# A change to a kernel

A Trainium2 kernel in Tile for eight cores. Each change is traced through the code before it is run; then its result is given, and at the end why.

## The inputs

From the reference program:

~~~python
D_MODEL = 1024
BATCH = 1
SEQ = 1024
DEPTH = 1
GRID_W = 64
CTX_LEN = 256
NA_HEADS = 8
NA_DH = 64
NA_W = NA_HEADS * NA_DH
NA_KH = 8
NA_KW = 16
GDN_HEADS = 4
GDN_DK = 128
GDN_DV = 128
GDN_W = GDN_HEADS * GDN_DV
GDN_QKV_W = 2 * GDN_HEADS * GDN_DK + GDN_W
GDN_CHUNK = 64
CONV_K = 5
ROPE_AXIS_DIM = GDN_DK // 2
ROPE_BASE = 10000.0
EPS = 1e-6
MIX_W = NA_W + GDN_W
IN_WIDTHS = (NA_W, NA_W, NA_W, NA_W, GDN_QKV_W, GDN_W, 2 * GDN_HEADS, 2 * GDN_HEADS)
IN_DIM = sum(IN_WIDTHS)
IN_SPLITS = tuple(int(s) for s in np.cumsum(IN_WIDTHS)[:-1])
kernel_name = 'hybrid_natten_gdn_diffusion_block'
_drawn_inputs = setup_float32
def setup_float32(seed: int = 0) -> dict:
    key = jax.random.key(0)
    ks = jax.random.split(key, 16)
    f32 = jnp.float32
    nrm = lambda kk, shape, s: jax.random.normal(kk, shape, f32) * s
    x = nrm(ks[0], (BATCH, SEQ, D_MODEL), 1.0)
    c = nrm(ks[1], (BATCH, D_MODEL), 1.0)
    ctx = nrm(ks[2], (BATCH, CTX_LEN, D_MODEL), 1.0)
    c_ctx = nrm(ks[3], (D_MODEL,), 1.0)
    w_ada = nrm(ks[4], (DEPTH, D_MODEL, 3 * D_MODEL), 0.5 * D_MODEL ** -0.5)
    b_ada = nrm(ks[5], (DEPTH, 3 * D_MODEL), 0.01)
    g_pre = 1.0 + nrm(ks[6], (DEPTH, D_MODEL), 0.02)
    g_post = 1.0 + nrm(ks[7], (DEPTH, D_MODEL), 0.02)
    w_in = nrm(ks[8], (DEPTH, D_MODEL, IN_DIM), D_MODEL ** -0.5)
    conv_w = nrm(ks[9], (DEPTH, CONV_K, GDN_QKV_W), CONV_K ** -0.5)
    rpb = nrm(ks[10], (DEPTH, NA_HEADS, 2 * NA_KH - 1, 2 * NA_KW - 1), 0.1)
    A_log = jnp.log(jax.random.uniform(ks[11], (DEPTH, 2, GDN_HEADS), f32, 1.0, 16.0))
    dt = jnp.exp(jax.random.uniform(ks[12], (DEPTH, 2, GDN_HEADS), f32,
                                    math.log(1e-3), math.log(1e-1)))
    dt_bias = dt + jnp.log(-jnp.expm1(-dt))
    gdn_norm_w = 1.0 + nrm(ks[13], (DEPTH, GDN_DV), 0.02)
    w_out = nrm(ks[14], (DEPTH, MIX_W, D_MODEL), MIX_W ** -0.5)
    return {'x': x, 'c': c, 'ctx': ctx, 'c_ctx': c_ctx, 'w_ada': w_ada, 'b_ada': b_ada,
            'g_pre': g_pre, 'g_post': g_post, 'w_in': w_in, 'conv_w': conv_w, 'rpb': rpb,
            'A_log': A_log, 'dt_bias': dt_bias, 'gdn_norm_w': gdn_norm_w, 'w_out': w_out}
def setup_float32(seed=0):
    import zlib
    import numpy as np
    out = dict(_drawn_inputs(seed))
    spreads = {}
    factors = {'b_ada': 4.821, 'g_pre': 6.551, 'g_post': 8.0, 'rpb': 8.0, 'gdn_norm_w': 8.0}
    for name, (base, spread) in spreads.items():
        noise = np.random.default_rng([zlib.crc32(name.encode()), seed]).standard_normal(out[name].shape)
        drawn = base * np.exp(spread * noise) if base else spread * noise
        out[name] = jnp.asarray(drawn.astype(out[name].dtype))
    for name, factor in factors.items():
        out[name] = (out[name] * factor).astype(out[name].dtype)
    return out
def setup_inputs():
    return {k: jnp.asarray(v).astype(jnp.bfloat16) for k, v in setup_float32(0).items()}
~~~

## The kernel

This version passes the check below. Parts that the changes do not touch are left out, as marked.

~~~python
import numpy as np
import ml_dtypes
from concourse import mybir
import concourse.bass as bass
from concourse.libnrt import get_dma_mask_from_physical, logical_to_physical_core_id
from concourse.kernels.custom_comms.mesh import (
    tile_mesh_allgather_device,
    tile_mesh_alltoall_device,
)
AF = mybir.ActivationFunctionType
ALU = mybir.AluOpType
AX = mybir.AxisListType
BF = mybir.dt.bfloat16
HF = mybir.dt.float16
F32 = mybir.dt.float32
NEG = -1.0e30
G8 = [list(range(8))]
KSET = [(0, 4), (0, 4), (0, 5), (1, 6), (2, 7), (3, 8), (4, 8), (4, 8)]
LEVELS = [1, 2, 4, 8, 16, 32, 64]
def input_shard_spec():
    a8 = ("core_a", "core_b", "hbm")
    return {"w_ada": (None, None, a8), "x": (None, a8, None), "ctx": (None, a8, None)}
def _bf(a):
    return np.ascontiguousarray(np.asarray(a, np.float32).astype(ml_dtypes.bfloat16))
def _hf(a):
    return np.ascontiguousarray(np.asarray(a, np.float32).astype(np.float16))
def _mkap(ap, dims):
    from concourse.ap import AP
    return AP(tensor=ap.tensor, offset=ap.offset, ap=dims)
def _peers(arm):
    base = arm.logical - arm.logical % 8
    def to(r):
        ph = logical_to_physical_core_id(base + r, arm.node_id_4)
        return ph % 8, get_dma_mask_from_physical(int(arm) % 128, ph)
    return arm.logical % 8, to
def _arrivals(arm):
    base = arm.logical - arm.logical % 8
    me = int(arm) % 128
    return sum(bin(get_dma_mask_from_physical(logical_to_physical_core_id(base + q, arm.node_id_4), me)).count("1") for q in range(8))
def _tables():
# ... lines 41 to 53 left out
    C = np.concatenate([np.cos(ar), np.cos(ar), np.cos(ac), np.cos(ac)], 1)
    S = np.concatenate([-np.sin(ar), np.sin(ar), -np.sin(ac), np.sin(ac)], 1)
# ... lines 56 to 69 left out
    lm = np.zeros((128, 7, 64), np.float32)
    for l, b in enumerate(LEVELS):
        nb = np.arange(64) // b
        lm[:, l, :] = -1.0 * ((j[:, None] // b) == (2 * nb[None, :] + 1))
# ... lines 74 to 80 left out
    for bi, (dl, mk) in enumerate(deltas):
# ... lines 82 to 88 left out
        nm[:, bi, :] = np.where(ok, 0.0, -NEG)
    t["nmask"] = _bf(nm)
    return t
def kernel(tc, ins, outs):
    nc = tc.nc
    out = outs[0]
    T = _tables()
    D = {k: nc.inline_tensor(v, name="tb_" + k) for k, v in T.items()}
    sy = nc.sync
    from contextlib import ExitStack
    with ExitStack() as es:
# ... lines 100 to 102 left out
        dp = es.enter_context(tc.tile_pool(name="dp", bufs=1, space=bass.MemoryType.DRAM))
        tmp = es.enter_context(tc.sbuf_pool(name="tmp", bufs=1))
        def bank(dt=F32, name="b"):
            return ps.tile([128, 512 if dt == F32 else 1024], dt, name=name, tag="b")
        def t_(shape, dt=HF, name=None, tag=None):
            return sb.tile(shape, dt, name=name, tag=tag or name)
# ... lines 109 to 132 left out
        ch = t_([128, 704], name="ch")
        ident, rev = ch[:, 0:128], ch[:, 128:256]
        lmask = ch[:, 256:704].rearrange("p (l c) -> p l c", l=7)
        pid = sy.partition_id()
# ... lines 137 to 151 left out
        def ldg(s):
            sy.dma_start(out=wg[:, :, s, :], in_=wv[:, :, bass.ds(hd * 128 + (2048 + 512 * s), 128)])
# ... lines 154 to 172 left out
        scr = dp.tile([1, 640], BF, name="scr")
        Brev = t_([128, 14, 64], BF, name="Brev")
        sel = t_([42, 1280], name="sel")
        nmask = t_([128, 12, 128], BF, name="nmask")
        def warm(n, rhs):
            wm = bank(F32, "wm")
            w = rhs.shape[-1]
            for _ in range(n):
                last = nc.tensor.matmul(wm[:, 0:w], identb, rhs, start=True, stop=True)
            return last
# ... lines 183 to 187 left out
        def pt_(shape, name, dt=F32):
            return sb.tile(shape, dt, name=name)
        junk = tmp.tile([128, 1024], BF, name="junk", tag="junk", bufs=2)
        junk2 = tmp.tile([128, 1024], BF, name="junkb", tag="junk", bufs=2)
# ... lines 192 to 196 left out
        def rstd(r_, c_, n_):
            nc.vector.tensor_tensor(out=r_[:], in0=ss[0:n_, c_:c_ + 1], in1=ss[0:n_, c_ + 1:c_ + 2], op=ALU.add)
            nc.vector.tensor_scalar(out=r_[:], in0=r_[:], scalar1=1.0 / 1024, scalar2=1e-6, op0=ALU.mult, op1=ALU.add)
            return nc.gpsimd.tensor_tensor(out=r_[:], in0=r_[:], in1=nhalf[0:n_, 0:1], op=ALU.pow)
# ... lines 201 to 210 left out
        pX = [ps2.tile([128, 1024], F32, name=f"pX{i}", tag="na") for i in range(2)]
        def px_(k):
            return pX[k // 2 % 2][:, (k // 4 * 2 + k % 2) * 128:(k // 4 * 2 + k % 2) * 128 + 128]
# ... lines 214 to 223 left out
        def send_h(cc, h):
            return cc.remote_dma_broadcast_einops(hT[h][:].rearrange("p r k c -> p r (k c)"), hs[h][:].rearrange("p k c -> p (k c)"),
                                                  remote_sem=cc.sems[h], repeat="R p f -> S p R f")
# ... lines 227 to 251 left out
        ldg(2)
        Xm = [t_([128, 7, 5, 128], name=f"Xm{g}") for g in range(2)]
        wtm = t_([128, 8, 208], BF, name="wtm")
        sy.dma_start(out=alog[:, 0:1], in_=ins["A_log"][0].rearrange("d h -> (d h)")[bass.ds(dr * 4 + hd, 1)].partition_broadcast(128))
# ... lines 256 to 289 left out
        nc.vector.tensor_tensor(out=madd[:], in0=mall[:].rearrange("p r (j v) -> p (r j) v", v=2),
                                in1=pvs[:, 16:40].unsqueeze(2).to_broadcast([128, 24, 2]), op=ALU.add)
        Gm = t_([128, 8, 2], F32, name="Gm")
        nc.vector.scalar_tensor_tensor(out=Gm[:], in0=madd[:, 8:16, :], scalar=1.0, in1=pvs[:, 40:48].unsqueeze(2).to_broadcast([128, 8, 2]),
                                       op0=ALU.add, op1=ALU.mult)
        shb = t_([128, 8], name="shb")
        nc.vector.tensor_copy(out=shb[:], in_=madd[:, 0:8, 0])
        wgs = t_([128, 8, 3, 128], name="wgs")
        def scaled(dst, src, k, eng):
            if eng == "v":
                return nc.vector.tensor_scalar(out=dst, in0=src, scalar1=Gm[:, k, 0:1], scalar2=None, op0=ALU.mult)
            if eng == "p":
                return nc.gpsimd.tensor_scalar(out=dst, in0=src, scalar1=Gm[:, k, 0:1], scalar2=None, op0=ALU.mult)
            return nc.scalar.activation(out=dst, in_=src, func=AF.Identity, scale=Gm[:, k, 0:1])
        for k in range(8):
            scaled(wgs[:, k, 0:2], wg[:, k, 0:2], k, "vva"[k % 3])
        hct = t_([128, 8, 32], F32, name="hct")
        nc.vector.tensor_tensor(out=hct[:], in0=pC[:, 0:256].rearrange("p (k c) -> p k c", k=8), in1=Gm[:, :, 1:2].to_broadcast([128, 8, 32]), op=ALU.mult)
        hsd = nc.vector.tensor_tensor(out=hsc[:], in0=hct[:], in1=madd[:, 0:8, 1:2].to_broadcast([128, 8, 32]), op=ALU.add)
        with tc.issue_after(rscp.ins):
            for g in range(2):
                xmz = nc.gpsimd.memset(Xm[g][:, 0], 0.0)
        with tc.issue_after(xmz.ins):
            incs += [send_h(cc, h) for h in (1, 2, 3)]
# ... lines 314 to 324 left out
        with tc.issue_after(trig.ins):
            nc.gpsimd.memset(ch[0:1, 0:1], 0.0)
            nc.gpsimd.memset(wtm[0:1, :, 192:193], 0.0)
            for w_ in (ropet, wtm, wqk, tri, gnw, wout, nmask, sel):
                nc.gpsimd.memset(w_[(slice(0, 1),) + (slice(None),) + (slice(0, 1),) * (len(w_.shape) - 2)], 0.0)
            nc.gpsimd.dma_start(out=scr[:, :], in_=zpad[:])
# ... lines 331 to 344 left out
        def rev_rp(aft):
            with tc.issue_after(aft.ins):
                nc.gpsimd.tensor_copy(out=rp[:, 1, :], in_=_mkap(rv, [list(rv.ap[0]), [-1, 31]]))
        sy.dma_start(out=sel[:], in_=D["sel"][:, :])
        sy.dma_start(out=nmask[:], in_=D["nmask"][:, :, :])
        wd = t_([128, 15, 128], name="wd")
        es2 = ExitStack()
# ... lines 352 to 369 left out
        DT = [t_([128, 5, 128], name=f"DT{g}") for g in range(2)]
        lm5 = t_([128, 7, 5, 64], name="lm5")
        offd = t_([128, 128], name="offd")
        AU = [t_([128, 5, 128], name=f"AU{g}") for g in range(2)]
        def inits(aft):
            with tc.issue_after(aft.ins):
                for g in range(2):
                    nc.gpsimd.tensor_copy(out=Dm[g][:], in_=ident.unsqueeze(1).to_broadcast([128, 5, 128]))
                    nc.gpsimd.tensor_copy(out=DT[g][:], in_=ident.unsqueeze(1).to_broadcast([128, 5, 128]))
                for g in range(2):
                    pass
                nc.gpsimd.tensor_scalar(out=offd[:], in0=ident, scalar1=-1.0, scalar2=1.0, op0=ALU.mult, op1=ALU.add)
                for l in range(7):
                    nc.gpsimd.tensor_copy(out=lm5[:, l], in_=lmask[:, l:l + 1, :].to_broadcast([128, 5, 64]))
        O = t_([128, 14, 128], name="O")
        R = t_([128, 14, 128], name="R")
        OFF = (0, 4, 9)
        def chunk(s, n, d):
            if n < 2:
                return (O, R)[n][:, OFF[s] + 4, :]
            a = (n - 2) % 4
            return (O if n < 6 else R)[:, bass.ds(d * (3 - 2 * a) + a + OFF[s], 1), :].rearrange("p a b -> p (a b)")
        def QN(n, d):
            return chunk(0, n, d)
        ec = [0]
        def evac(out, in_):
            if ec[0] % 2 == 0:
                nc.scalar.copy(out=out, in_=in_)
            else:
                nc.vector.tensor_copy(out=out, in_=in_)
            ec[0] += 1
        def hx(k, lo, n):
            return hT[k // 2][:, lo:lo + n, k % 2, :]
        pbs = pt_([128, 3, 4], "pbs")
        def shift_rows(dst, w_, n):
            for k in range(8):
                nc.tensor.matmul(dst, w_(k), shb[:, k:k + 1].to_broadcast([128, n]), start=k == 0, stop=k == 7)
        def proj_own():
            pb = bank(F32, "pb")
            pj = {s: bank(F32, f"pj{s}") for s in (1, 0, 2)}
            for s in range(2):
                shift_rows(pb[:, 4 * s:4 * s + 4], lambda k: wg[:, k, s, :], 4)
            warm(2, cb[:])
            pjl = [None]
            def pj_(k, sl):
                for s in sl:
                    pjl[0] = nc.tensor.matmul(pj[s][:].rearrange("p (a b) -> p a b", b=128), wgs[:, k, s, :], hT[k // 2][:, bass.ds(dr_t * 4, 4), k % 2, :], start=k == 0, stop=k == 7)
            for k in range(2):
                pj_(k, (1, 0))
            with tc.issue_after(pjl[0].ins):
                shift_rows(pb[:, 8:12], lambda k: wg[:, k, 2, :], 4)
            for k in range(2):
                pj_(k, (2,))
# ... lines 423 to 433 left out
        def proj_c():
            pj = bank(F32, "pj")
            for s in (1, 2):
                for k in range(8):
                    nc.tensor.matmul(pj[:, (s - 1) * 132:s * 132], wg[:, k, s, :], hc[:, k, bass.ds(dr_t * 128, 132)], start=k == 0, stop=k == 7)
            return nc.vector.tensor_copy(out=rawc[:], in_=pj[:, 0:264].rearrange("p (s c) -> p s c", s=2))
        def conv(s):
            pc = bank(F32, "pc")
            for a in (1, 2, 0, 3):
                for tap in range(5):
                    nc.tensor.matmul(pc[:, a * 128:(a + 1) * 128], rawx[:, s, a * 128 + tap:a * 128 + tap + 128], wd[:, s * 5 + tap, :], start=tap == 0, stop=tap == 4)
            nc.scalar.activation(out=O[:, OFF[s]:OFF[s] + 4, :], in_=pc[:].rearrange("p (a b) -> p a b", b=128), func=AF.Silu)
        def conv_c():
            pc = bank(F32, "pcc")
            for s in (1, 2):
                for tap in range(5):
                    nc.tensor.matmul(pc[:, (s - 1) * 128:s * 128], rawc[:, s - 1, tap:tap + 128], wd[:, s * 5 + tap, :], start=tap == 0, stop=tap == 4)
            return nc.scalar.activation(out=O[:, 8:14:5, :], in_=pc[:, 0:256].rearrange("p (a b) -> p a b", b=128), func=AF.Silu)
        Bq = t_([128, 12, 128], BF, name="Bq")
        def Bn(h):
            d0, n = ((0, 4), (4, 3), (1, 5))[h]
            v = Brev[:, 2 * d0, 63:64]
            return _mkap(v, [list(v.ap[0]), [128, n], [64, 2], [-1, 64]])
        zs = t_([128, 8, 128], name="zs")
        def tokproj(n):
            pz = bank(F32, "pz")
            w = 64 if n < 2 else 192
            pzv = pz[:, 0:2 * w].rearrange("p (a c) -> p a c", a=2)
            for a in range(2):
                for k in range(8):
                    h = hc[:, k, a * 128 + 2:a * 128 + 130] if n < 2 else hT[k // 2][:, n + a - 2, k % 2, :]
                    nc.tensor.matmul(pz[:, a * w:(a + 1) * w], h, wtm[:, k, 0:w], start=k == 0, stop=k == 7)
            if n >= 2:
                zt = tmp.tile([128, 2, 128], F32, name="zt", tag="zt", bufs=1)
                nc.scalar.activation(out=zt[:], in_=pzv[:, :, 64:192], func=AF.Tanh, scale=0.5)
                nc.vector.scalar_tensor_tensor(out=zs[:, n - 2:n, :], in0=zt[:], scalar=1.0, in1=pzv[:, :, 64:192], op0=ALU.add, op1=ALU.mult)
            nc.vector.tensor_scalar(out=Vaug[:, n:n + 2, :], in0=pzv[:, :, 0:64], scalar1=0.5, scalar2=None, op0=ALU.mult)
        def baproj():
# ... lines 472 to 476 left out
            pb = bank(F32, "pba")
            def part(lo, hi):
                for n in range(lo, hi):
                    for k in range(8):
                        h = hc[:, k, 128 * n + 2:128 * n + 130] if n < 2 else hT[k // 2][:, n - 2, k % 2, :]
                        nc.tensor.matmul(pb[:, 2 * n:2 * n + 2], h, wba[:, k, :], start=k == 0, stop=k == 7)
# ... lines 483 to 487 left out
            nc.vector.tensor_copy(out=bsel[:], in_=pb[:, 0:20].rearrange("p (n c) -> p c n", c=2))
            for lo, hi in ((0, 2), (2, 10)):
                v = bsel[:, 0:1, hi - 1:hi]
                back = _mkap(v, [list(v.ap[0]), [10, 2], [-1, hi - lo]])
                nc.vector.tensor_tensor(out=bdif[:, :, lo:hi], in0=back, in1=bsel[:, :, lo:hi], op=ALU.subtract)
            nc.vector.scalar_tensor_tensor(out=bsel[:], in0=bdif[:], scalar=dirf[:, 128:129], in1=bsel[:], op0=ALU.mult, op1=ALU.add)
            yield bsel[:].rearrange("p c n -> p (c n)")
        sk = [t_([128, 4], F32, name=f"sk{i}") for i in range(3)]
        def sumsq(src, dst, n, mul):
            for a in range(n):
                jk = tmp.tile([128, 128], HF, name="jk", tag="jk", bufs=2)
                nc.scalar.activation(out=jk[:], in_=src[:, a, :], func=AF.Square, accum_out=dst[:, a:a + 1])
            nc.vector.tensor_scalar(out=dst[:, 0:n], in0=dst[:, 0:n], scalar1=mul, scalar2=mul * 1e-6, op0=ALU.mult, op1=ALU.add)
            return nc.gpsimd.tensor_tensor(out=dst[:, 0:n], in0=dst[:, 0:n], in1=nhalf[:, 0:n], op=ALU.pow)
        def l2n(src, dst, n):
            for a in range(n):
                li = nc.vector.tensor_scalar(out=src[:, a, :], in0=src[:, a, :], scalar1=dst[:, a:a + 1], scalar2=None, op0=ALU.mult)
            return li
        def do_rope(xv):
            r1_ = tmp.tile([128, 4, 128], HF, name="r1_", tag="r1_", bufs=2)
            r2_ = tmp.tile([128, 4, 128], HF, name="r2_", tag="r2_", bufs=2)
            nc.vector.tensor_tensor(out=r1_[:], in0=xv, in1=rope[:, 0, :, :], op=ALU.mult)
            xw = xv.rearrange("p a (x h d) -> p (a x) h d", x=2, h=2)
            sw = rope[:, 1, :, :].rearrange("p a (x h d) -> p (a x) h d", x=2, h=2)
            rw = r2_[:].rearrange("p a (x h d) -> p (a x) h d", x=2, h=2)
            for h in range(2):
                nc.vector.tensor_tensor(out=rw[:, :, h, :], in0=xw[:, :, 1 - h, :], in1=sw[:, :, h, :], op=ALU.mult)
            nc.vector.tensor_tensor(out=xv, in0=r1_[:], in1=r2_[:], op=ALU.add)
# ... lines 516 to 518 left out
        npj = {}
        def na_proj(g, part=None):
            n = 512 if g < 2 else 256
            if part != 1:
                npj[g] = bank(F32, "pj")
            pj = npj[g]
            for k in range(8) if part is None else range(4 * part, 4 * part + 4):
                if g < 2:
                    napl[0] = nc.tensor.matmul(pj[:].rearrange("p (a b) -> p a b", b=128), wqk[:, k, :], hx(k, 4 * g, 4), start=k == 0, stop=k == 7)
                else:
                    nc.tensor.matmul(pj[:, 0:256], wqk[:, k, :], hc[:, k, 2:258], start=k == 0, stop=k == 7)
            if part == 0:
                return
            if g < 2:
                nc.scalar.mul(out=qa[:, g * 512:g * 512 + n], in_=pj[0:64, 0:n], mul=-0.125)
            nc.vector.tensor_copy(out=ka[:, g * 512:g * 512 + n], in_=pj[64:128, 0:n])
        pjl_ = proj_own()
        ph = bank(F32, "ph")
        esp = ExitStack()
        esp.enter_context(tc.issue_after(pjl_.ins))
        for s in range(3):
            for k in range(8):
                e = hT[k // 2][:, 3, k % 2, 126:128]
                e = _mkap(e, [list(e.ap[0]), [256 - 126, 2], [1, 2]])
                nc.tensor.matmul(ph[:, 4 * s:4 * s + 4].rearrange("p (a b) -> p a b", a=2), wgs[:, k, s, :], e, start=k == 0, stop=k == 7)
        esp.close()
        phv = pt_([128, 3, 4], "phv")
        nc.vector.tensor_tensor(out=phv[:], in0=ph[:, 0:12].rearrange("p (s t) -> p s t", t=4), in1=pbs[:], op=ALU.add)
        nc.vector.tensor_scalar(out=rawx[:, :, 0:2], in0=phv[:, :, 0:2], scalar1=dirf[:, 128:129], scalar2=None, op0=ALU.mult)
        rwi = nc.vector.tensor_scalar(out=rawx[:, :, 514:516], in0=phv[:, :, 2:4], scalar1=dirf[:, 129:130], scalar2=None, op0=ALU.mult)
        with tc.issue_after(rwi.ins):
            nc.vector.tensor_copy(out=hc[:, :, 2:258].rearrange("p k (s c) -> p s k c", c=32), in_=hTc[:])
        for k in range(8):
            hk = hT[k // 2][:, :, k % 2, :]
            e = "vvvapppp"[k]
            if e == "v":
                with tc.issue_after(rwi.ins):
                    nc.vector.tensor_scalar(out=hk, in0=hk, scalar1=Gm[:, k, 0:1], scalar2=madd[:, k, 0:1], op0=ALU.mult, op1=ALU.add)
            elif e == "p":
                hkp = nc.gpsimd.tensor_scalar(out=hk, in0=hk, scalar1=Gm[:, k, 0:1], scalar2=madd[:, k, 0:1], op0=ALU.mult, op1=ALU.add)
            else:
                nc.scalar.activation(out=hk, in_=hk, func=AF.Identity, scale=Gm[:, k, 0:1], bias=madd[:, k, 0:1])
        rev_rp(hkp)
        sy.dma_start(out=scr[0, 48:48 + 465].rearrange("(a b) -> a b", b=31), in_=rp[:, 1, :])
        for a2 in range(2):
            src = _mkap(scr[0, 31 * (1 - a2):31 * (1 - a2) + 1], [[1, 64], [31, 14], [1, 64]])
            sy.dma_start(out=Brev[a2 * 64:(a2 + 1) * 64, :, :], in_=src)
        sy.dma_start(out=wout[:], in_=ins["w_out"][0].rearrange("(k p) n -> p k n", p=128))
        kqT = t_([128, 10, 2, 128], name="kqT", tag="wgs")
        kvp = t_([128, 10, 2, 128], name="kvp")
        kp, vp = kvp[:, :, 0, :], kvp[:, :, 1, :]
        def pqpp(lo, aft=None, cp=None):
            pq = bank(F32, "pq")
            w = 2 if lo else 1
            for n in (lo, lo + 1):
                c = (n - lo) * w * 128
                nc.tensor.matmul(pq[:, c:c + 128], chunk(1, n, dr_t), perm[:], start=True, stop=True)
                if lo:
                    nc.tensor.matmul(pq[:, c + 128:c + 256], chunk(0, n, dr_t), perm[:], start=True, stop=True)
            def ev():
                (nc.scalar.copy if lo >= 6 else nc.vector.tensor_copy)(out=kqT[:, lo:lo + 2, 0:w, :], in_=pq[:, 0:w * 256].rearrange("p (a w b) -> p a w b", a=2, w=w))
            if aft is not None:
                with tc.issue_after(aft.ins):
                    ev()
            else:
                ev()
            pp_ = bank(F32, "pp")
            for n in (lo, lo + 1):
                c = (n - lo) * 256
                nc.tensor.matmul(pp_[:, c:c + 128], perm[:], chunk(1, n, dr_t), start=True, stop=True)
                nc.tensor.matmul(pp_[:, c + 128:c + 256], perm[:], chunk(2, n, dr_t), start=True, stop=True)
            (cp or nc.scalar.copy)(out=kvp[:, lo:lo + 2], in_=pp_[:].rearrange("p (a w b) -> p a w b", a=2, w=2))
        bap = baproj()
        next(bap)
        conv(1)
        conv(0)
        conv(2)
        rci = proj_c()
        sumsq(O[:, 4:8], sk[1], 4, 1.0)
        do_rope(O[:, 4:8])
        with tc.issue_after(rci.ins):
            l2n(O[:, 4:8], sk[1], 4)
        sumsq(O[:, 0:4], sk[0], 4, 128.0)
        do_rope(O[:, 0:4])
        l2i = l2n(O[:, 0:4], sk[0], 4)
        next(bap)
        bsel = next(bap)
        csil = conv_c()
        ptrig = sumsq(O[:, 8:9], sk[2], 1, 1.0)
        l2n(O[:, 8:9], sk[2], 1)
        with tc.collective(replica_groups=G8, sems=1, stream="pair", shared_outs=[R[:]]) as cc:
            for arm in tc.SwitchCoreId([mybir.EngineType.Pool], n=512):
                r, to = _peers(arm)
                pp, mm = to(r ^ 1)
                cc.remote_dma(R[:], O[:], remote_sem=cc.sems[0], pid=pp, routing_id=arm.pa.rid, dma_engine_mask=mm)
                cc.wait_inc(cc.sems[0], bin(mm).count("1"), acquire=[R[:]])
        inits(ptrig)
        with tc.issue_after(ptrig.ins):
            for h, (lo, hi) in enumerate(((0, 4), (4, 7), (7, 12))):
                nc.gpsimd.tensor_tensor(out=Bq[:, lo:hi, :].rearrange("p d (b c) -> p d b c", b=2), in0=nmask[:, lo:hi, :].rearrange("p d (b c) -> p d b c", b=2), in1=Bn(h), op=ALU.subtract)
            for g, l in ((0, 1), (0, 2), (0, 3), (0, 4), (0, 5), (0, 6), (1, 1), (1, 2), (1, 3), (1, 4), (1, 5), (1, 6)):
                nc.gpsimd.tensor_copy(out=Xm[g][:, l], in_=ident.unsqueeze(1).to_broadcast([128, 5, 128]))
        tokproj(2)
        gps = bank(F32, "gps")
        nc.tensor.matmul(gps[:, 0:20], permf, bsel, start=True, stop=True)
        beta = pt_([128, 10], "beta")
        with tc.issue_after(csil.ins):
            bi = nc.scalar.activation(out=beta[:], in_=gps[:, 0:10], func=AF.Tanh, scale=0.5)
        nc.vector.tensor_scalar(out=beta[:], in0=beta[:], scalar1=0.5, scalar2=0.5, op0=ALU.mult, op1=ALU.add)
        sp = pt_([128, 10], "sp")
        with tc.issue_after(bi.ins):
            spi = nc.scalar.activation(out=sp[:], in_=gps[:, 10:20], func=AF.Softplus, bias=al[:, 1:2])
        dume = pt_([128, 1], "dume")
        with tc.issue_after(spi.ins):
            nc.scalar.activation(out=dume[:], in_=epsc[:], func=AF.Exp)
        for c_ in (0, 32):
            ggi = nc.vector.tensor_scalar(out=gg2[:, c_:c_ + 10], in0=sp[:], scalar1=eA[:, 0:1], scalar2=-1.0, op0=ALU.mult, op1=ALU.mult)
        gg = gg2[:, 0:10]
        tokproj(4)
        pqpp(2, cp=nc.vector.tensor_copy)
        AQ = t_([128, 10, 2, 128], name="AQ", tag="AQ")
        dec = t_([128, 10, 128], name="dec", tag="xx0")
        def mk_AQ(n):
            pk = bank(F32, "pkk")
            w = 2 if n >= 2 else 1
            nc.tensor.matmul(pk[:, 0:w * 128], kqT[:, n, 0, :], kqT[:, n, 0:w, :].rearrange("p a b -> p (a b)"), start=True, stop=True)
            nc.vector.scalar_tensor_tensor(out=AQ[:, n, 0:w, :], in0=pk[:, 0:w * 128].rearrange("p (a b) -> p a b", b=128), scalar=beta[:, n:n + 1],
                                           in1=dec[:, n:n + 1, :].to_broadcast([128, w, 128]), op0=ALU.mult, op1=ALU.mult)
        qkT = AQ[:, :, 1, :]
        bkd = t_([128, 10, 128], name="bkd", tag="xx4")
        nkg = t_([128, 10, 128], name="nkg", tag="xx5")
        qd = t_([128, 10, 128], name="qd", tag="xx7")
        ani = t_([128, 8, 128], name="ani")
        agi = t_([128, 8, 128], name="agi", tag="agi")
        nm = pt_([128, 8], "nm")
        nmc = pt_([128, 8], "nmc")
        rcp = pt_([128, 8], "rcp")
        sums = pt_([128, 8], "sums")
        def na_geo(i):
            j0, j1 = KSET[i]
            nk = j1 - j0
            b0 = (j0 - i + 3) if i in (0, 1, 6, 7) else 7 + (j0 - i + 2)
            return j0, nk, b0, nk * 128 + 256
        Ps, PTs = {}, {}
        def na_S(i):
            j0, nk, b0, W = na_geo(i)
            pS = ps2.tile([128, 1024], F32, name="pSc", tag="na")
            qi = qa[:, i * 128:(i + 1) * 128]
            with tc.issue_after(nas[0].ins):
                nc.tensor.matmul(pS[:, nk * 128:W], qi, ka[:, 1024:1280], start=True, stop=True)
            nc.tensor.matmul(pS[:, 0:512], qi, ka[:, j0 * 128:j0 * 128 + 512], start=True, stop=True)
            if nk == 5:
                nc.tensor.matmul(pS[:, 512:640], qi, ka[:, j0 * 128 + 512:j0 * 128 + 640], start=True, stop=True)
            nc.vector.tensor_reduce(out=nmc[:, i:i + 1], in_=pS[:, nk * 128:W], axis=AX.X, op=ALU.min)
            nc.vector.tensor_tensor_reduce(out=pS[:, 0:nk * 128], in0=pS[:, 0:nk * 128], in1=Bq[:, b0:b0 + nk, :].rearrange("p a b -> p (a b)"),
                                           scale=1.0, scalar=nmc[:, i:i + 1], op0=ALU.add, op1=ALU.min, accum_out=nm[:, i:i + 1])
            P = tmp.tile([128, 896], HF, name="P", tag="P", bufs=2)
            nc.scalar.activation(out=P[:, 0:W], in_=pS[:, 0:W], func=AF.Exp, scale=-1.0, bias=nm[:, i:i + 1], accum_out=sums[:, i:i + 1])
            Ps[i] = P
        def na_T(i):
            j0, nk, b0, W = na_geo(i)
            pT = bank(HF, "pTt")
            for a in range(nk + 2):
                nc.tensor.transpose(pT[:, a * 128:(a + 1) * 128], Ps[i][:, a * 128:(a + 1) * 128], ident)
            PT = tmp.tile([128, 896], HF, name="PT", tag="PT", bufs=2)
            nc.scalar.copy(out=PT[:, 0:W], in_=pT[:, 0:W])
            PTs[i] = PT
        def na_O(i):
            j0, nk, b0, W = na_geo(i)
            PT = PTs[i]
            pO = bank(F32, "pO")
            vch = [j0 + a + 2 for a in range(nk)] + [0, 1]
            for a, vc in enumerate(vch):
                nc.tensor.matmul(pO[:, 0:64], PT[:, a * 128:(a + 1) * 128], Vaug[:, vc, :], start=a == 0, stop=a == nk + 1)
            nc.vector.reciprocal(out=rcp[:, i:i + 1], in_=sums[:, i:i + 1])
            nc.vector.scalar_tensor_tensor(out=ani[:, i:i + 1, 0:64], in0=pO[:, 0:64].unsqueeze(1), scalar=rcp[:, i:i + 1], in1=zs[:, i:i + 1, 0:64], op0=ALU.mult, op1=ALU.mult)
        def half(ap, b, par):
            return ap.rearrange("p (n t b) -> p t n b", t=2, b=b)[:, par]
        def halves(ap, b, par):
            return ap.rearrange("p a (n t b) -> p t (a n) b", t=2, b=b)[:, par]
        xml = [None]
        def unit(g):
            eng = nc.gpsimd if g else nc.vector
            with ExitStack() as e2:
                if not g:
                    e2.enter_context(tc.issue_after(xml[0].ins))
                eng.tensor_tensor(out=AU[g][:], in0=AQ[:, g * 5:g * 5 + 5, 0, :], in1=offd[:].unsqueeze(1).to_broadcast([128, 5, 128]), op=ALU.mult)
                return eng.tensor_tensor(out=AU[g][:], in0=AU[g][:], in1=ident.unsqueeze(1).to_broadcast([128, 5, 128]), op=ALU.add)
        def inv_X(l, b, g):
            px = bank(F32, "px")
            for a in range(5):
                nas[0] = nc.tensor.matmul(px[:, a * 64:(a + 1) * 64].rearrange("p (n b) -> p n b", b=b), AU[g][:, a, :] if l else AQ[:, g * 5 + a, 0, :], half(Dm[g][:, a, :], b, 0), start=True, stop=True)
            xml[0] = nc.vector.tensor_tensor(out=halves(Xm[g][:, l], b, 0), in0=px[:, 0:320].rearrange("p (n b) -> p n b", b=b),
                                    in1=lm5[:, l].rearrange("p a (n b) -> p (a n) b", b=b), op=ALU.mult)
        def inv_D(l, b, g):
            pd = bank(F32, "pdd")
            if l == 0:
                nc.tensor.matmul(pd[:, 0:320].rearrange("p (n b) -> p n b", b=b), ident, halves(Dm[g][:], b, 0), start=True, stop=False)
            for a in range(5):
                o = pd[:, a * 64:(a + 1) * 64].rearrange("p (n b) -> p n b", b=b)
                nc.tensor.matmul(o, DT[g][:, a, :], half(Xm[g][:, l, a, :], b, 0), start=l > 0, stop=l > 0 or a == 4)
            (nc.vector.tensor_copy if g and l == 6 else nc.scalar.copy)(out=halves(Dm[g][:], b, 0), in_=pd[:, 0:320].rearrange("p (n b) -> p n b", b=b))
            if l < 6:
                pe = bank(F32, "pe")
                if l == 0:
                    nc.tensor.matmul(pe[:, 0:320].rearrange("p (n b) -> p n b", b=b), ident, halves(DT[g][:], b, 1), start=True, stop=False)
                for a in range(5):
                    o = pe[:, a * 64:(a + 1) * 64].rearrange("p (n b) -> p n b", b=b)
                    nc.tensor.matmul(o, Xm[g][:, l, a, :], half(DT[g][:, a, :], b, 1), start=l > 0, stop=l > 0 or a == 4)
                if g:
                    nc.scalar.copy(out=halves(DT[g][:], b, 1), in_=pe[:, 0:320].rearrange("p (n b) -> p n b", b=b))
                else:
                    nc.vector.tensor_copy(out=halves(DT[g][:], b, 1), in_=pe[:, 0:320].rearrange("p (n b) -> p n b", b=b))
        Yt = t_([128, 10, 128], name="Yt", tag="wd")
        ZT = t_([128, 10, 128], name="ZT", tag="rawx")
        Mt = t_([128, 10, 128], name="Mt", tag="wada")
        QT = t_([128, 10, 128], name="QT")
        def yz1(lo, hi):
            p1 = bank(F32, "p1")
            for n in range(lo, hi):
                nc.tensor.matmul(p1[:, (n - lo) * 128:(n - lo + 1) * 128], Dm[n // 5][:, n % 5, :], bkd[:, n, :], start=True, stop=True)
            nc.scalar.copy(out=Yt[:, lo:hi, :], in_=v5(p1, 0, hi - lo))
            lx = max(lo, 2)
            if lx < hi:
                p3 = bank(F32, "p3")
                for n in range(lx, hi):
                    nc.tensor.matmul(p3[:, (n - lx) * 128:(n - lx + 1) * 128], Dm[n // 5][:, n % 5, :], qkT[:, n, :], start=True, stop=True)
                nc.vector.tensor_copy(out=ZT[:, lx:hi, :], in_=v5(p3, 0, hi - lx))
        def yz2(lo, hi):
            p2 = bank(F32, "p2")
            for n in range(lo, hi):
                nc.tensor.matmul(p2[:, (n - lo) * 128:(n - lo + 1) * 128], nkg[:, n, :], Yt[:, n, :], start=True, stop=True)
            nc.scalar.copy(out=Mt[:, lo:hi, :], in_=v5(p2, 0, hi - lo))
            lx = max(lo, 2)
            if lx < hi:
                p4 = bank(F32, "p4")
                for n in range(lx, hi):
                    o = p4[:, (n - lx) * 128:(n - lx + 1) * 128]
                    nc.tensor.matmul(o, nkg[:, n, :], ZT[:, n, :], start=True, stop=False)
                    nc.tensor.matmul(o, qd[:, n, :], perm[:], start=False, stop=True)
                (nc.scalar.copy if lo >= 5 else nc.vector.tensor_copy)(out=QT[:, lx:hi, :], in_=v5(p4, 0, hi - lx))
        St = [t_([128, 128], name=f"St{n}") for n in range(10)]
        def scan(n):
            if n < 9:
                pS = bank(F32, "pS")
                nc.tensor.matmul(pS[:, 0:128], Yt[:, n, :], vp[:, n, :], start=True, stop=n == 0)
                if n:
                    nc.tensor.matmul(pS[:, 0:128], Mt[:, n, :], St[n][:], start=False, stop=True)
                    nc.vector.scalar_tensor_tensor(out=St[n + 1][:], in0=St[n][:], scalar=gl[:, n:n + 1], in1=pS[:, 0:128], op0=ALU.mult, op1=ALU.add)
                else:
                    nc.vector.tensor_copy(out=St[n + 1][:], in_=pS[:, 0:128])
            if n >= 2:
                po = bank(F32, "po")
                nc.tensor.matmul(po[:, 0:128], ZT[:, n, :], vp[:, n, :], start=True, stop=False)
                sl = nc.tensor.matmul(po[:, 0:128], QT[:, n, :], St[n][:], start=False, stop=True)
                nc.scalar.copy(out=agi[:, bass.ds(dr_a * (7 - 2 * (n - 2)) + n - 2, 1), :], in_=po[:, 0:128].unsqueeze(1))
                return sl
        gp = bank(F32, "gp")
        nc.tensor.matmul(gp[0:42, 32:160], gg2[:], tri[:], start=True, stop=True)
        nc.tensor.matmul(gp[:, 0:10], tri[:], gg, start=True, stop=True)
        gpi2 = nc.tensor.matmul(gp[:, 16:26], ones_f[:], gg, start=True, stop=True)
        hl = t_([42, 128], name="hl")
        nc.vector.tensor_scalar(out=hl[:], in0=gp[0:42, 32:160], scalar1=1.0 / 16, scalar2=None, op0=ALU.mult)
        hli = nc.vector.scalar_tensor_tensor(out=hl[32:42, :], in0=gp[32:42, 32:160], scalar=1.0 / 16, in1=hl[32:42, :], op0=ALU.mult, op1=ALU.subtract)
        ngc = pt_([128, 10], "ngc")
        nc.vector.tensor_scalar(out=ngc[:], in0=gp[:, 0:10], scalar1=-1.0, scalar2=None, op0=ALU.mult)
        eg = pt_([128, 10], "eg")
        nc.scalar.activation(out=eg[:], in_=gp[:, 0:10], func=AF.Exp)
        gl = pt_([128, 10], "gl")
        nc.scalar.activation(out=gl[:], in_=gp[:, 16:26], func=AF.Exp)
        ek = pt_([128, 10], "ek")
        nc.vector.tensor_tensor(out=ek[:], in0=gp[:, 16:26], in1=ngc[:], op=ALU.add)
        nc.scalar.activation(out=ek[:], in_=ek[:], func=AF.Exp)
        kk2 = pt_([128, 10], "kk2")
        nc.vector.tensor_tensor(out=kk2[:], in0=ek[:], in1=beta[:], op=ALU.mult)
        kk3 = pt_([128, 10], "kk3")
        nc.vector.tensor_scalar(out=kk3[:], in0=eg[:], scalar1=-1.0, scalar2=None, op0=ALU.mult)
        def v5(p, lo, hi):
            return p[:, lo * 128:hi * 128].rearrange("p (a b) -> p a b", b=128)
        def mk_dec(lo, hi):
            pd = ps2.tile([128, 1024], F32, name="pd", tag="na")
            nc.tensor.matmul(v5(pd, 0, hi - lo), identb, negm.unsqueeze(1).to_broadcast([128, hi - lo, 128]), start=True, stop=False)
            for n in range(lo, hi):
                nc.tensor.matmul(pd[:, (n - lo) * 128:(n - lo + 1) * 128], sel[:, n * 128:(n + 1) * 128], hl[:], start=False, stop=n == hi - 1)
            for n in range(lo, hi):
                nc.scalar.activation(out=dec[:, n, :], in_=pd[:, (n - lo) * 128:(n - lo + 1) * 128], func=AF.Exp, bias=ngc[:, n:n + 1])
        nas = [gpi2]
        tokproj(6)
        mk_dec(0, 2)
        mk_dec(2, 5)
        pqpp(4)
        pqpp(0)
        egp = bank(F32, "egp")
        nc.tensor.matmul(egp[:, 0:10], permf, eg[:], start=True, stop=True)
        egn = pt_([128, 10], "egn")
        nc.vector.tensor_copy(out=egn[:], in_=egp[:, 0:10])
        def mk_bk(n):
            nc.gpsimd.tensor_scalar(out=bkd[:, n, :], in0=kp[:, n, :], scalar1=kk2[:, n:n + 1], scalar2=None, op0=ALU.mult)
            nc.gpsimd.tensor_scalar(out=nkg[:, n, :], in0=kp[:, n, :], scalar1=kk3[:, n:n + 1], scalar2=None, op0=ALU.mult)
        for n in range(5):
            mk_AQ(n)
        def second():
            for n in range(5, 10):
                mk_AQ(n)
            ui = unit(1)
            with tc.issue_after(ui.ins):
                for n in range(10):
                    mk_bk(n)
                nc.gpsimd.tensor_scalar(out=ani[:, :, 64:128], in0=zs[:, :, 64:128], scalar1=0.5, scalar2=None, op0=ALU.mult)
        def mk_qd():
            for n in range(2, 10):
                nc.gpsimd.tensor_scalar(out=qd[:, n, :], in0=QN(n, dr_p), scalar1=egn[:, n:n + 1], scalar2=None, op0=ALU.mult)
        fill = {0: (lambda: (tokproj(8), na_proj(2)), lambda: (na_proj(0), tokproj(0))),
                1: (lambda: (pqpp(6), pqpp(8)), lambda: (mk_dec(5, 7), mk_dec(7, 10), second(), na_S(0))),
                2: (lambda: na_S(1), lambda: (na_proj(1), na_T(0))),
                3: (lambda: na_S(2), lambda: (na_T(1), na_O(0), mk_qd())),
                4: (lambda: na_S(3), lambda: (na_T(2), na_O(1))),
                5: (lambda: na_S(4), lambda: (na_T(3), na_O(2))),
                6: (lambda: na_S(5), lambda: (na_T(4), na_O(3))),
                7: (lambda: (yz1(0, 3), yz1(3, 5), na_S(6)), lambda: (na_T(5), na_O(4), yz2(0, 3), yz2(3, 5))),
                8: (lambda: na_T(6), lambda: (yz1(5, 7), scan(0), na_S(7), na_O(5), scan(1), yz1(7, 10), scan(2), na_O(6), yz2(5, 7)))}
        for t in range(9):
            if t < 7:
                inv_X(t, LEVELS[t], 0)
            if t == 0:
                unit(0)
            if t >= 2:
                inv_X(t - 2, LEVELS[t - 2], 1)
            fill[t][0]()
            if t < 7:
                inv_D(t, LEVELS[t], 0)
            if t >= 2:
                inv_D(t - 2, LEVELS[t - 2], 1)
            fill[t][1]()
        scan(3)
        na_T(7)
        scan(4)
        yz2(7, 10)
        na_O(7)
        ano = t_([128, 8, 128], name="ano")
        tile_mesh_alltoall_device(tc, ano[:], ani[:], "R p S f -> S p R f", replica_groups=G8, stream="na")
        gz = t_([128, 4, 128], name="gz")
        nc.gpsimd.tensor_tensor(out=gz[:].rearrange("p h (t c) -> p h t c", t=2), in0=ano[:, :, 64:128].rearrange("p (h t) c -> p h t c", t=2),
                                in1=gnw[:].rearrange("p (t c) -> p t c", t=2).unsqueeze(1).to_broadcast([128, 4, 2, 64]), op=ALU.mult)
        mixT = t_([128, 4, 128], name="mixT", tag="PdX")
        mixG = [t_([128, 2, 128], name=f"mixG{i}") for i in range(2)]
        py = [ps2.tile([128, 1024], F32, name=f"py{i}", tag="na") for i in range(2)]
        def out_na(h, m):
            nc.tensor.matmul(py[h][:, 0:512], mixT[:, m, :], wout[:, m, h * 512:(h + 1) * 512], start=m == 0, stop=False)
        for n in range(5, 10):
            sci = scan(n)
        with tc.issue_after(sci.ins):
            pmx = bank(HF, "pmx")
            for m in range(4):
                nc.tensor.transpose(pmx[0:64, m * 128:(m + 1) * 128], ano[:, 2 * m, 0:64], ident[:])
                nc.tensor.transpose(pmx[64:128, m * 128:(m + 1) * 128], ano[:, 2 * m + 1, 0:64], ident[:])
        nc.vector.tensor_copy(out=mixT[:], in_=pmx[:, 0:512].rearrange("p (a b) -> p a b", b=128))
        for m in range(4):
            out_na(0, m)
        sq = pt_([128, 1], "sq")
        nc.scalar.activation(out=sq[:], in_=agi[:, 7, 0:1], func=AF.Square)
        nc.scalar.activation(out=sq[:], in_=sq[:], func=AF.Sqrt)
        gdg = t_([128, 8, 128], name="gdg")
        for k in range(8):
            nc.vector.tensor_scalar(out=gdg[:, k, :], in0=identb, scalar1=ggc[:, k:k + 1], scalar2=None, op0=ALU.mult)
        grow = t_([128, 1024], F32, name="grow")
        for h in range(2):
            pg = bank(F32, "pg")
            nc.tensor.matmul(pg[:, :], ones_b[:], gdg[:, 4 * h:4 * h + 4, :].rearrange("p a b -> p (a b)"), start=True, stop=True)
            nc.vector.tensor_copy(out=grow[:, h * 512:(h + 1) * 512], in_=pg[:, :])
        ago = t_([128, 8, 128], name="ago")
        tile_mesh_alltoall_device(tc, ago[:], agi[:], "R p S f -> S p R f", replica_groups=G8, stream="gdn")
        po = [bank(F32, f"pog{i}") for i in range(2)]
        for i in range(2):
            for h in (2 * i, 2 * i + 1):
                o = po[i][:, h % 2 * 128:h % 2 * 128 + 128]
                nc.tensor.matmul(o, ident[:], ago[:, 2 * h, :], start=True, stop=False)
                nc.tensor.matmul(o, rev[:], ago[:, 2 * h + 1, :], start=False, stop=True)
        for m in range(4):
            out_na(1, m)
        warm(3, wout[:, 0, 0:512])
        sso = [pt_([128, 2], f"sso{i}") for i in range(2)]
        rso = [pt_([128, 2], f"rso{i}") for i in range(2)]
        mg = [t_([128, 2, 128], name=f"mg{i}") for i in range(2)]
        dg = [t_([128, 2, 128], name=f"dg{i}") for i in range(2)]
        def gate(i):
            nc.vector.tensor_tensor(out=mg[i][:], in0=po[i][:, 0:256].rearrange("p (a b) -> p a b", b=128), in1=gz[:, 2 * i:2 * i + 2, :], op=ALU.mult)
        gate(1)
        for i in range(2):
            for h in range(2):
                jk = tmp.tile([128, 128], HF, name="jko", tag="jk", bufs=2)
                nc.scalar.activation(out=jk[:], in_=po[i][:, h * 128:(h + 1) * 128], func=AF.Square, accum_out=sso[i][:, h:h + 1])
            nc.scalar.activation(out=rso[i][:], in_=sso[i][:], func=AF.Sqrt, scale=1.0 / 128, bias=epsc[:, 0:1])
            if i == 0:
                gate(0)
            nc.vector.reciprocal(out=rso[i][:], in_=rso[i][:])
            for h in range(2):
                nc.vector.tensor_scalar(out=dg[i][:, h, :], in0=ident, scalar1=rso[i][:, h:h + 1], scalar2=None, op0=ALU.mult)
        for i in range(2):
            pmg = bank(F32, "pmg")
            for h in range(2):
                nc.tensor.matmul(pmg[:, h * 128:(h + 1) * 128], mg[i][:, h, :], dg[i][:, h, :], start=True, stop=True)
            if i:
                nc.vector.tensor_copy(out=mixG[1][:], in_=pmg[:, 0:256].rearrange("p (a b) -> p a b", b=128))
            else:
                nc.scalar.copy(out=mixG[0][:], in_=pmg[:, 0:256].rearrange("p (a b) -> p a b", b=128))
        ssy = pt_([128, 2], "ssy")
        for h in range(2):
            for m in range(4):
                nc.tensor.matmul(py[h][:, 0:512], mixG[m // 2][:, m % 2, :], wout[:, 4 + m, h * 512:(h + 1) * 512], start=False, stop=m == 3)
        for h in range(2):
            junk = tmp.tile([128, 1024], BF, name="junk3", tag="junk", bufs=2)
            nc.scalar.activation(out=junk[:, 0:512], in_=py[h][:, 0:512], func=AF.Square, accum_out=ssy[:, h:h + 1])
            if h == 0:
                b0 = pt_([128, 1], "b0")
                nc.vector.tensor_scalar(out=b0[:], in0=ssy[:, 0:1], scalar1=1.0 / 1024, scalar2=1e-6, op0=ALU.mult, op1=ALU.add)
        rsy = pt_([128, 1], "rsy")
        nc.scalar.activation(out=rsy[:], in_=ssy[:, 1:2], func=AF.Sqrt, scale=1.0 / 1024, bias=b0[:, 0:1])
        nc.vector.reciprocal(out=rsy[:], in_=rsy[:])
        NP = 4
        resb = [t_([128, 1024 // NP], BF, name=f"resb{c}") for c in range(NP)]
        fin = [t_([128, 8, 1024 // NP], BF, name=f"fin{c}", tag=f"hT{c}") for c in range(NP)]
        for c in range(NP):
            cs = slice(c * (1024 // NP), (c + 1) * (1024 // NP))
            res = tmp.tile([128, 1024 // NP], HF, name="res", tag="res", bufs=1)
# ... lines 944 to 958 left out
~~~

## The check

Each version is built for the chip and then run in the instruction-level simulator with its race detector on. The run must end, and the outputs must be finite and agree with the reference within bounds. A version can fail by a data race, a semaphore race, a deadlock, NaN or inf, wrong values, a read of memory that it has not written, or a refusal by the build. The simulator fills memory that was never written with NaN and refuses most reads of bytes that still belong to an earlier tile. Tile gives a tile its slot at its first write; tiles of one tag take their slots in the order in which the code first writes them, while other ready work may be reordered; a deadlock over slots is found when the kernel is built.

## Change 1, to the kernel above

~~~diff
--- before.py
+++ after.py
@@ -613,11 +613,18 @@
                 cc.remote_dma(R[:], O[:], remote_sem=cc.sems[0], pid=pp, routing_id=arm.pa.rid, dma_engine_mask=mm)
                 cc.wait_inc(cc.sems[0], bin(mm).count("1"), acquire=[R[:]])
         inits(ptrig)
+        def xmi(g, ls):
+            for l in ls:
+                xl = nc.gpsimd.tensor_copy(out=Xm[g][:, l], in_=ident.unsqueeze(1).to_broadcast([128, 5, 128]))
+            return xl
         with tc.issue_after(ptrig.ins):
+            xmi(0, (1,))
             for h, (lo, hi) in enumerate(((0, 4), (4, 7), (7, 12))):
-                nc.gpsimd.tensor_tensor(out=Bq[:, lo:hi, :].rearrange("p d (b c) -> p d b c", b=2), in0=nmask[:, lo:hi, :].rearrange("p d (b c) -> p d b c", b=2), in1=Bn(h), op=ALU.subtract)
-            for g, l in ((0, 1), (0, 2), (0, 3), (0, 4), (0, 5), (0, 6), (1, 1), (1, 2), (1, 3), (1, 4), (1, 5), (1, 6)):
-                nc.gpsimd.tensor_copy(out=Xm[g][:, l], in_=ident.unsqueeze(1).to_broadcast([128, 5, 128]))
+                bql = nc.gpsimd.tensor_tensor(out=Bq[:, lo:hi, :].rearrange("p d (b c) -> p d b c", b=2), in0=nmask[:, lo:hi, :].rearrange("p d (b c) -> p d b c", b=2), in1=Bn(h), op=ALU.subtract)
+        with tc.issue_after(bql.ins):
+            xmi(0, (2, 3))
+            xmi(1, (1,))
+            xml_ = xmi(0, (4,))
         tokproj(2)
         gps = bank(F32, "gps")
         nc.tensor.matmul(gps[:, 0:20], permf, bsel, start=True, stop=True)
@@ -820,40 +827,58 @@
         def second():
             for n in range(5, 10):
                 mk_AQ(n)
-            ui = unit(1)
+            with tc.issue_after(xml_.ins):
+                ui = unit(1)
             with tc.issue_after(ui.ins):
+                xmi(1, (2,))
+                xmi(0, (5,))
+                xmi(1, (3,))
+                xmi(0, (6,))
+                xmi(1, (4, 5, 6))
                 for n in range(10):
                     mk_bk(n)
                 nc.gpsimd.tensor_scalar(out=ani[:, :, 64:128], in0=zs[:, :, 64:128], scalar1=0.5, scalar2=None, op0=ALU.mult)
         def mk_qd():
             for n in range(2, 10):
                 nc.gpsimd.tensor_scalar(out=qd[:, n, :], in0=QN(n, dr_p), scalar1=egn[:, n:n + 1], scalar2=None, op0=ALU.mult)
-        fill = {0: (lambda: (tokproj(8), na_proj(2)), lambda: (na_proj(0), tokproj(0))),
-                1: (lambda: (pqpp(6), pqpp(8)), lambda: (mk_dec(5, 7), mk_dec(7, 10), second(), na_S(0))),
-                2: (lambda: na_S(1), lambda: (na_proj(1), na_T(0))),
-                3: (lambda: na_S(2), lambda: (na_T(1), na_O(0), mk_qd())),
-                4: (lambda: na_S(3), lambda: (na_T(2), na_O(1))),
-                5: (lambda: na_S(4), lambda: (na_T(3), na_O(2))),
-                6: (lambda: na_S(5), lambda: (na_T(4), na_O(3))),
-                7: (lambda: (yz1(0, 3), yz1(3, 5), na_S(6)), lambda: (na_T(5), na_O(4), yz2(0, 3), yz2(3, 5))),
-                8: (lambda: na_T(6), lambda: (yz1(5, 7), scan(0), na_S(7), na_O(5), scan(1), yz1(7, 10), scan(2), na_O(6), yz2(5, 7)))}
-        for t in range(9):
+        fill = {0: (lambda: (pqpp(6), pqpp(8)), lambda: (mk_dec(5, 7), mk_dec(7, 10), second())),
+                1: (lambda: na_proj(0), lambda: na_proj(2)),
+                2: (lambda: na_S(0), lambda: (tokproj(8), tokproj(0))),
+                3: (lambda: na_S(1), lambda: (na_proj(1), na_T(0), mk_qd())),
+                4: (lambda: na_S(2), lambda: (na_T(1), na_O(0))),
+                5: (lambda: na_S(3), lambda: (na_T(2), na_O(1))),
+                6: (lambda: na_S(4), lambda: (na_T(3), na_O(2))),
+                7: (lambda: (yz1(0, 3), yz1(3, 5), na_S(5)), lambda: (na_T(4), na_O(3), yz2(0, 3), yz2(3, 5)))}
+        for t in range(8):
             if t < 7:
                 inv_X(t, LEVELS[t], 0)
             if t == 0:
                 unit(0)
-            if t >= 2:
-                inv_X(t - 2, LEVELS[t - 2], 1)
+            if t >= 1:
+                inv_X(t - 1, LEVELS[t - 1], 1)
             fill[t][0]()
             if t < 7:
                 inv_D(t, LEVELS[t], 0)
-            if t >= 2:
-                inv_D(t - 2, LEVELS[t - 2], 1)
+            if t >= 1:
+                inv_D(t - 1, LEVELS[t - 1], 1)
             fill[t][1]()
+        yz1(5, 7)
+        scan(0)
+        na_S(6)
+        na_T(5)
+        scan(1)
+        yz1(7, 10)
+        na_O(4)
+        scan(2)
+        na_O(5)
+        yz2(5, 7)
+        na_S(7)
+        na_T(6)
         scan(3)
         na_T(7)
         scan(4)
         yz2(7, 10)
+        na_O(6)
         na_O(7)
         ano = t_([128, 8, 128], name="ano")
         tile_mesh_alltoall_device(tc, ano[:], ani[:], "R p S f -> S p R f", replica_groups=G8, stream="na")
~~~

### Trace

1. Hunks in order.
 - Hunk 1, pool queue: adds `xmi(g, ls)`. `Xm[0][:, 1]` is filled before the three `Bq` subtractions, and levels (0; 2, 3), (1; 1), (0; 4) are filled after `bql`. The other fills leave this place.
 - Hunk 2, `second()`: `unit(1)` now issues after `xml_`. Seven remaining `Xm` fills come after `ui`, ahead of `mk_bk` and the `ani` scaling.
 - Hunk 2, `fill`: `pqpp(6)`, `pqpp(8)`, `mk_dec(5..10)` and `second()` move to t=0. `na_proj(0)` and `na_proj(2)` move to t=1, `tokproj(8)` and `tokproj(0)` to t=2, and `na_S(0)` to t=2.
 - Hunk 2, loop: group 1 trails group 0 by one trip instead of two, over 8 trips instead of 9. The former t=8 work becomes a straight tail. Tags touched include `b`, `na`, `P`, `PT`.

2. Are all twelve fills of `Xm` still present? For g=0: 1; 2, 3; 4; 5; 6. For g=1: 1; 2; 3; 4, 5, 6. That is six each, and level 0 is set by the `memset(Xm[g][:, 0], 0.0)` lines. In code order each fill precedes the `inv_X` that overwrites half of it: the last fills are traced at t=0, while `inv_X(1, 2, 1)` is traced at t=2. `ident` is a 16-bit SBUF operand and `Xm` is SBUF, so the Pool copy is legal. Closed by the fill lists.

3. Can the new `issue_after` edges form a cycle? `bql` follows `ptrig`; `xml_` is the last copy after `bql`; `ui` follows `xml_`; the late fills follow `ui`. Each source is traced before its dependents, all on Pool. `unit(1)` needs `AQ[5..9]`, made by `mk_AQ` just above it, and those products need none of the late fills. No cycle.

4. Group 1, first trips. At t=0 `pqpp(6)` and `pqpp(8)` write `kqT[6..9]`, and `pqpp(4)` had written 4 and 5. `mk_dec(5, 7)` and `mk_dec(7, 10)` write `dec[5..9]`, so `mk_AQ(5..9)` has its inputs. At t=1 `inv_X(0, 1, 1)` reads `AQ[5..9]` and `Dm[1]`, the latter set by `inits`. At t=2, l=1 reads `AU[1]`, set by `unit(1)`. Last trip, t=7: `inv_X(6, 64, 1)` and `inv_D(6, 64, 1)` finish `Dm[1]`, and `yz1(5, 7)` comes after the loop. Closed.

5. Does `mk_bk` read `kp` too early? It reads `kvp[0..9]`. The pairs come from `pqpp(2)`, `pqpp(4)`, `pqpp(0)`, `pqpp(6)`, `pqpp(8)`, all traced before `second()`. Closed.

6. The last line of `second()` is `nc.gpsimd.tensor_scalar(out=ani[:, :, 64:128], in0=zs[:, :, 64:128], ...)`. Which rows of `zs` exist at that point? The operand covers all eight rows. The writer is `tokproj(n)`, through `out=zs[:, n - 2:n, :]`, for n >= 2.
 - `tokproj(2)` writes rows 0, 1; `tokproj(4)` rows 2, 3; `tokproj(6)` rows 4, 5. All three are traced before the loop.
 - `tokproj(8)` writes rows 6, 7. Before the change it ran in `fill[0][0]`, ahead of `second()` in `fill[1][1]`.
 - After the change `second()` runs in `fill[0][1]` and `tokproj(8)` in `fill[2][1]`, two trips later.

7. Could scheduling put the read after that write? Dependencies follow traced accesses. The read of rows 6 and 7 is traced first and the write later, so the pair is a write after a read: `tokproj(8)` is held behind the Pool read. No second scaling of `ani[:, :, 64:128]` follows `tokproj(8)`.

8. Does anything else fill rows 6 and 7? `zs` is created as `t_([128, 8, 128], name="zs")` under its own tag, and the only printed writer is `tokproj`. Parts of `baproj` and a few lines before `npj` are not printed, and the verdict takes no writer from them. The two rows hold 2 × 64 needed elements per partition that no printed line has written, on every schedule.

9. What becomes of the values? `ani[:, 6:8, 64:128]` goes out in the `"na"` all-to-all, arrives in `ano[:, :, 64:128]`, is multiplied into `gz`, then reaches `mg` and the output. The unwritten bytes hold NaN if fresh, or an earlier tile's data if the range was reused, and the simulator refuses the latter. The Pool read is the first failing event.

10. Neighbourhood attention order: `na_S(0)` at t=2 needs `qa`, `ka[0:512]` and `ka[1024:1280]`, written at t=1. `na_S(2)` at t=4 needs `ka[512:640]`, from `na_proj(1)` at t=3. `na_O(0)` at t=4 reads `Vaug` rows 0 to 5, rows 0 and 1 from `tokproj(0)` at t=2. `na_O(3)` at t=7 reads up to row 7, and `na_O(4)` in the tail reads row 8, from `tokproj(8)`. `na_O(6)` and `na_O(7)` read `zs[..., 0:64]` rows 6 and 7 long after t=2. Only the gate half is early.

11. Slots in the tail, two each. `P`: `na_S(6)` takes the slot of `P4`, read by `na_T(4)` at t=7; `na_S(7)` takes that of `P5`, read by `na_T(5)`. `PT`: `na_T(6)` follows `na_O(4)`, and `na_T(7)` follows `na_O(5)`. No reuse waits on a later reader.

12. Scan tail: `scan(2)` needs `QT[2]` from `yz2(0, 3)` at t=7. `scan(3)` and `scan(4)` need `yz1(3, 5)` and `yz2(3, 5)`, also t=7. `scan(5..9)` follow `yz2(5, 7)` and `yz2(7, 10)`. Closed.

13. One fault stands, certain on every schedule: `second()` reads `zs` rows 6 and 7 before `tokproj(8)` writes them. NaN in the output would be its consequence. The forecast is a read of memory that was never written.

Verdict before the run: it reads memory that it has not written, or goes out of bounds (chance of passing: 4 in 100).

### Result

The version read memory that it had not written, or went out of bounds.

~~~text
concourse.bass_interp.WorkerFailure: Worker process crashed during simulation: 1 (exit code 1), 3 (exit code 1), 4 (exit code 1), 5 (exit code 1), 7 (exit code 1), 8 (exit code 1)
Worker 1 raised RuntimeError: Attempt to read data for sbuf tensor zs_414 (id: 88) accessed memory that's partially uninitialized
(The other workers' errors are in this exception's `raised`, and on stderr.)
~~~

## Trying a fix

Step 6 found it: the tensor `zs_414`, which worker 1 calls partially uninitialized, is `zs`, lacking rows 6 and 7 at the Pool scaling. The scaling must follow `tokproj(8)`; moving it into `mk_qd()` at t=3 keeps the new `fill` order, whereas an earlier `tokproj(8)` would undo part of it.

~~~diff
--- before.py
+++ after.py
@@ -838,8 +838,8 @@
                 for n in range(10):
                     mk_bk(n)
-                nc.gpsimd.tensor_scalar(out=ani[:, :, 64:128], in0=zs[:, :, 64:128], scalar1=0.5, scalar2=None, op0=ALU.mult)
         def mk_qd():
             for n in range(2, 10):
                 nc.gpsimd.tensor_scalar(out=qd[:, n, :], in0=QN(n, dr_p), scalar1=egn[:, n:n + 1], scalar2=None, op0=ALU.mult)
+            nc.gpsimd.tensor_scalar(out=ani[:, :, 64:128], in0=zs[:, :, 64:128], scalar1=0.5, scalar2=None, op0=ALU.mult)
         fill = {0: (lambda: (pqpp(6), pqpp(8)), lambda: (mk_dec(5, 7), mk_dec(7, 10), second())),
                 1: (lambda: na_proj(0), lambda: na_proj(2)),
~~~

`mk_qd()` is traced at t=3, after `tokproj(8)` at t=2, so the scaling depends on all four writers of `zs` and still precedes the all-to-all of `ani`. It fills columns 64 to 127, apart from the columns `na_O` writes. No tile or slot is added. What remains is a second fault in the reordered loop, such as a slot deadlock over tag `b`, whose pool size is not printed; the `P` and `PT` reuses look sound. Chance of passing: 88 in 100.

The patched version passed the check.

The run confirms that the moved scaling clears the failure and that no second fault, such as the slot deadlock the forecast feared, stood behind it; the patched version was not run on a chip. The patch cures the fault, because the read is now traced after all four writers. It gives up the place in `second()` behind `ui`. By the same rule, directly after `tokproj(8)` in the t=2 fill should serve as well.

## Why change 1 failed

The rule is settled Tile behaviour: a dependency points at accesses traced earlier, so a write traced after a read waits for the read and cannot supply it. Before the change, `tokproj(8)` in `fill[0][0]` stood ahead of `second()` in `fill[1][1]`, and that order alone protected the read.

A chip would be harmed too (not run): the Pool instruction would scale whatever bytes lay there into `ani[:, 6:8, 64:128]`, and nothing scales those rows again before the `"na"` all-to-all feeds `gz`, `mg` and the output.

The trace in hindsight. The forecast was right, by the right cause. Step 6 decided it, by setting the eight-row operand against the row pairs that `tokproj` writes; step 7 closed the hope that scheduling would reorder the pair, and step 8 that another printed writer exists. Step 8 set aside left-out lines. The message names the tensor, not the rows or the instruction; together with the patch, which moves only this read and passed, it shows that no left-out line fills rows 6 and 7 in time. Step 9 left open fresh bytes or an earlier tile's; the message says uninitialized. The passes over group 1, `P`, `PT` and the scan tail agree with the patched version, which keeps those lines and passed.

To carry over. When a reordering moves a producer that fills a buffer a few rows at a time, list the rows written before each whole-buffer read in traced order; a write traced after the read is held behind it and cannot supply the data.
